# A change to a kernel

A Trainium2 kernel in raw Bass. Each change is traced through the code before it is run; then its result is given, and at the end why.

## The inputs

From the reference program:

~~~python
D_MODEL = 1024
BATCH = 1
SEQ = 256
DEPTH = 1
HEAD_DIM = 64
N_ATTN_HEADS = (D_MODEL // 2) // HEAD_DIM
ATTN_WIDTH = N_ATTN_HEADS * HEAD_DIM
MOBA_BLOCK = 256
MOBA_TOPK = 3
Q_CHUNK = 128
SGU_WIDTH = D_MODEL // 2
N_SGU_GROUPS = 8
SGU_GROUP_DIM = SGU_WIDTH // N_SGU_GROUPS
SGU_CHUNK = 128
D_FF = 4 * D_MODEL
N_MOD = 6
IN_WIDTH = 3 * ATTN_WIDTH + 2 * SGU_WIDTH + 2 * D_MODEL
EPS = 1e-6
_first_inputs = first_inputs
_narrow_inputs = first_inputs
DEPTH_2 = 2
GRID_W = 64
CTX_LEN = 256
MLA_HEADS = 8
Q_LORA = 256
KV_LORA = 128
QK_NOPE = 64
QK_ROPE = 32
V_HEAD = 64
QK_HEAD = QK_NOPE + QK_ROPE
ROPE_BASE = 10000.0
Q_BLOCK = 128
FNET_GROUPS = 4
FNET_GROUP_DIM = 64
FNET_C = FNET_GROUPS * FNET_GROUP_DIM
CONV_C = 256
CONV_W = 31
N_BRANCH = 3
PEER_HEADS = 8
N_KEYS = 128
N_EXPERTS = N_KEYS * N_KEYS
D_KEY = 128
PEER_TOPK = 16
PEER_CHUNK = 128
KV_IN = KV_LORA + QK_ROPE
REST_SPLITS = [Q_LORA, Q_LORA + FNET_C, Q_LORA + FNET_C + 2 * CONV_C]
def setup_inputs(seed=0):
    out = dict(first_inputs(seed))
    for name, value in second_inputs(seed + 1).items():
        if name != "x":
            out[name + "_2"] = value
    return out
def setup_inputs(seed=0):
    import zlib
    import numpy as np
    out = dict(_drawn_inputs(seed))
    spreads = {}
    factors = {'ctx_2': 8.0,
     'c_ctx_2': 8.0,
     'b_mod_2': 8.0,
     'g_norm1_2': 8.0,
     'g_ckv_2': 8.0,
     'w_ukv_2': 4.322,
     'g_cq_2': 8.0,
     'w_uq_2': 8.0,
     'g_qn_2': 8.0,
     'g_kn_2': 8.0,
     'b_dw_2': 8.0,
     'g_cln_2': 8.0,
     'b_cln_2': 8.0,
     'wb_attn_2': 4.219,
     'g_norm2_2': 8.0,
     'w_query_2': 3.843,
     'sub_keys_2': 3.848,
     'u_tab_2': 4.317,
     'v_tab_2': 3.868}
    for name, (base, spread) in spreads.items():
        noise = np.random.default_rng([zlib.crc32(name.encode()), seed]).standard_normal(out[name].shape)
        drawn = base * np.exp(spread * noise) if base else spread * noise
        out[name] = jnp.asarray(drawn.astype(out[name].dtype))
    for name, factor in factors.items():
        out[name] = (out[name] * factor).astype(out[name].dtype)
    return out
~~~

## The kernel

This version passes the check below. Parts that the changes do not touch are left out, as marked.

~~~python
import concourse.bass as bass
from concourse import mybir
from contextlib import ExitStack
P = 128
D = 1024
DT = D // P
SEQ = 256
TALL = 2 * SEQ
EPS = 1e-6
LAYERS = 2
HEADS1, HD1 = 8, 64
SGU_W, SGU_G = 512, 8
FF_T = 4096 // P
MH, QK, NOPE, ROPE, VH = 8, 96, 64, 32, 64
# ... lines 15 to 40 left out
def two_blocks_kernel(nc, A, out):
# ... lines 42 to 45 left out
    MUL, ADD, SUB = ALU.mult, ALU.add, ALU.subtract
    ctx = ExitStack()
    with ctx:
# ... lines 49 to 51 left out
        def sem(name):
            if name not in sems:
                sems[name] = ctx.enter_context(nc.semaphore(name))
            return sems[name]
        X = sb("X", [P, DT, TALL])
        H = sb("H", [P, DT, TALL])
# ... lines 58 to 71 left out
        cond2 = sb("cond2", [P, DT, 2])
        mod1 = sb("mod1", [P, 48])
        mod2 = sb("mod2", [P, LAYERS, 48, 2])
        onecol = sb("onecol", [P, 31])
# ... lines 76 to 78 left out
        stat = sb("stat", [P, 4, 16])
# ... lines 80 to 90 left out
        def view(at, *shape, dt=None, parts=P):
            n = 1
            for s in shape:
                n *= s
            words = n if dt is None else (n + 1) // 2
            assert at + words <= ARENA
            ap = arena[0:parts, at:at + words]
            if dt is not None:
                ap = ap.bitcast(dt)
            if len(shape) == 2:
                ap = ap.rearrange("p (a b) -> p a b", b=shape[1])
            if len(shape) == 3:
                ap = ap.rearrange("p (a b c) -> p a b c", b=shape[1], c=shape[2])
            if len(shape) == 4:
                ap = ap.rearrange("p (a b c d) -> p a b c d", b=shape[1], c=shape[2], d=shape[3])
            return ap
# ... lines 107 to 119 left out
        mrg1 = view(18944, DT, SEQ)
        sq1 = view(20992, DT, SEQ)
        mask1 = view(23040, 2, SEQ)
# ... lines 123 to 128 stand in the diff
        PT2 = view(10240, 2, 4, SEQ)
        P2 = view(12288, 16, TALL)
# ... lines 131 to 152 left out
        sqx = view(12288, DT, TALL)
# ... lines 154 to 187 left out
        chunks = []
        def chunk(name, src, kt, n):
# ... lines 190 to 233 stand in the diff
                    chunk(("zg", l, j, b), win[:, :, at:at + 512], 8, 512)
                    chunk(("wb", l, j, b), rows(A[wb][l])[:, :, j * 512:(j + 1) * 512], kt, 512)
            for j in range(2):
                chunk(("out2", l, j), rows(A["w_out_2"][l])[:, :, j * 512:(j + 1) * 512], 8, 512)
            for j in range(2):
                chunk(("wq", l, j), rows(A["w_query_2"][l])[:, :, j * 512:(j + 1) * 512], 8, 512)
        chunk_at = {c[0]: i for i, c in enumerate(chunks)}
# ... lines 241 to 244 left out
        TILES = [(l, t) for l in range(LAYERS) for t in range(QC[l] // P, TALL // P)]
        def streams(l):
            return range(QC[l] // SEQ, 2)
        ATT = [("a1", None, 0, SEQ)] + [(f"a2{l}{s}", l, s * SEQ, (s + 1) * SEQ) for l in range(LAYERS) for s in streams(l)]
# ... lines 249 to 251 left out
        def _(pe):
# ... lines 253 to 257 left out
            def bank(name, routing=False):
                b = NA + turns[1] % 2 if routing else turns[0] % NA
                turns[routing] += 1
                group[name] = [None, b]
                newest[0] = name
                if uses[b]:
                    pe.wait_ge(sem(f"bank_free{b}"), uses[b])
                uses[b] += 1
                return ps[:, b, :]
            def full(last, name=None):
                group[name or newest[0]][0] = fulls[0]
                fulls[0] += 1
                last.then_inc(sem("psum_full"), 1)
# ... lines 271 to 276 left out
            def acc_mm(o, lhs, rhs):
                n = len(lhs)
                for k in range(n):
                    last = mm(o, lhs[k], rhs[k], start=(k == 0), stop=(k == n - 1))
                return last
            def features(name, w, col, src, kt, c0, c1, m=P, first=False):
                o = bank(name)
                for k in range(kt):
                    if first:
                        h_ready(k)
                    last = mm(o[0:m, 0:c1 - c0], w[:, k, col:col + m], src[:, k, c0:c1], start=(k == 0), stop=(k == kt - 1))
                full(last)
            turned = [0]
            def turn(name, n, j):
                turned[0] += 1
                pe.wait_ge(sem("rows_copied"), turned[0])
                o = ps[:, group[name][1], :]
                for t in range(4):
                    last = pe.transpose(o[:, (4 * j + t) * n:(4 * j + t + 1) * n], yev[0:n, (j % 2) * 512 + t * P:(j % 2) * 512 + (t + 1) * P], ident[0:n, 0:n])
                if j < 11:
                    last.then_inc(sem("rows_turned"), 1)
                else:
                    full(last, name)
            def modulation(name, parts, lhs, n, these=range(12)):
                for j in these:
                    if j == 0:
                        bank(name, True)
                    w = weights((*parts, j))
                    o = bank((name, "rows", j))
                    full(acc_mm(o[0:n, :], lhs, [w[:, k, :] for k in range(8)]))
                    done_with_weights()
                    if j:
                        turn(name, n, j - 1)
# ... lines 310 to 319 stand in the diff
                    pe.wait_ge(sem("squares_added"), summed)
                for k in (0, DT - 1) if summed else range(DT):
                    pe.wait_ge(sem("squares_ready"), DT * norms[0] + k + 1)
                    last = mm(o[:, 0:c1 - c0], ones[:, :], sq[:, k, c0:c1], start=(k == 0), stop=(k == DT - 1))
# ... lines 324 to 330 stand in the diff
                ktiles = nk // P
                for i in range(16 + 5):
                    if i < 16:
                        h, t = i // 2, i % 2
                        lhs, rhs = scores_of(h, t)
                        o = bank((tag, "s", i))
                        full(mm(o[:, 0:nk], lhs, rhs, start=True, stop=True))
                    if 0 <= i - 3 < 16:
                        pe.wait_ge(sem(f"{tag}_probs"), i - 2)
                        o = bank((tag, "t", i - 3))
                        for kt in range(ktiles):
                            last = pe.transpose(o[:, kt * P:(kt + 1) * P], prob[:, i - 3, kt * P:(kt + 1) * P], ident[:, :])
                        full(last)
                    if 0 <= i - 5 < 16 and (i - 5) % 2:
                        h = (i - 5) // 2
                        pe.wait_ge(sem(f"{tag}_probsT"), 2 * h + 2)
# ... lines 347 to 358 stand in the diff
                for t in range(4):
                    if j in (2, 4):
                        if t < 2:
                            o = bank(("in1", j, t))
                            full(acc_mm(o, [H[:, k, X0 + t * P:X0 + (t + 1) * P] for k in range(8)], [w[:, k, :] for k in range(8)]))
# ... lines 364 to 369 stand in the diff
            pe.wait_ge(sem("qkv1_ready"), 10)
            attention("a1", q1, k1, lambda kt: v1[:, kt, :], PT1, P1, 0, SEQ, scores1)
            pe.wait_ge(sem("sgu_ready"), 2)
            for p in range(4):
                o = bank(("sg", p))
                for c in range(2):
                    last = mm(o[:, c * SEQ:(c + 1) * SEQ], vs1[:, c, p * P:(p + 1) * P], wsg1[:, 2 * p:2 * p + 2, :], start=True, stop=True)
                full(last)
            pe.wait_ge(sem("mix1_ready"), 12)
            wa, ws = weights("pa1"), weights("ps1")
            for n in range(DT):
                o = bank(("mg1", n))
                acc_mm(o[:, 0:SEQ], [wa[:, k, n * P:(n + 1) * P] for k in range(4)], [att1[:, k, :] for k in range(4)])
# ... lines 383 to 414 stand in the diff
                for t in range(2):
                    features(("cq", l, t), w, KV_IN + t * P, H, 8, c0, TALL)
                done_with_weights()
                w = weights(("inB", l))
                for t in range(c0 // P, 4):
                    o = bank(("zf", l, t))
                    full(acc_mm(o[:, 0:FN_C], [H[:, k, t * P:(t + 1) * P] for k in range(8)], [w[:, k, :] for k in range(8)]))
                done_with_weights()
                w = weights(("inC", l))
                for t in (0, 2, 1, 3):
                    features(("zc", l, t), w, t * P, H, 8, c0, TALL)
                done_with_weights()
                pe.wait_ge(sem("lat_squares"), 2 * l + 1)
                o = bank(("ss_ckv", l))
                full(mm(o, ones[:, :], lsq[:, 0, :], start=True, stop=True))
                pe.wait_ge(sem("lat_squares"), 2 * l + 2)
                o = bank(("ss_cq", l))
                full(acc_mm(o[:, 0:TALL - c0], [ones[:, :]] * 2, [lsq[:, 1 + k, c0:TALL] for k in range(2)]))
                pe.wait_ge(sem("zf_ready"), 4 if l == 0 else 6)
                for s in streams(l):
                    for c in range(2):
                        o = bank(("dt", l, s, c))
                        full(acc_mm(o, [zft[:, 2 * s + t, c * P:(c + 1) * P] for t in range(2)], [dft[:, t, :] for t in range(2)]))
                for s in streams(l):
                    pe.wait_ge(sem("dft_ready"), 2 * (s + 1) if l == 0 else 6)
                    o = bank(("dc", l, s))
                    for c in range(2):
                        last = acc_mm(o[:, c * SEQ:(c + 1) * SEQ], [dftc[:, 0, :], dftc[:, 1, :]],
                                      [g1f[:, 2 * s + c, 0:SEQ], g1f[:, 2 * s + c, SEQ:512]])
                    full(last)
# ... lines 445 to 447 left out
                for t in range(4):
                    o = bank(("v", l, t))
                    full(mm(o, ckvn[:, t * P:(t + 1) * P], vcols, start=True, stop=True))
                sums = bank(("hsum", l), True)
                for i in range(16 + 1):
                    if i < 16:
                        h = i % 8
                        if i < 8:
                            o = bank(("hp", l, i))
                            full(mm(o[0:NOPE, :], wkv[:, 0, h * P:h * P + NOPE], ckvn[:, :], start=True, stop=True))
# ... lines 458 to 464 left out
                    if i >= 1:
                        k = i - 1
                        a = 0 if k < 8 else c0
                        pe.wait_ge(sem("head_squares"), 16 * l + i)
                        last = mm(sums[0:16, a:TALL], onecol[0:QK, 15 - k:31 - k], hsq[:, k % 3, a:TALL], start=(k == 0), stop=(k == 15))
# ... lines 470 to 477 stand in the diff
                    full(mm(o[0:QK, 0:TALL - a], ident[0:16, k:k + 1].to_broadcast([16, QK]), hrs[:, a:TALL], start=True, stop=True))
                pe.wait_ge(sem("conv_ready"), l + 1)
                o = bank(("cmean", l))
                full(acc_mm(o[:, 0:TALL - c0], [ones[:, :]] * 2, [acc[:, c, c0:TALL] for c in range(2)]))
# ... lines 482 to 485 left out
                o = bank(("cvar", l))
                full(acc_mm(o[:, 0:TALL - c0], [ones[:, :]] * 2, [csq[:, c, c0:TALL] for c in range(2)]))
                for i in range(2, 16 + 4):
                    if i < 16:
                        spread_root(i)
                    if i >= 4 and i % 2 == 0:
                        pair = (i - 4) // 2
                        pe.wait_ge(sem("head_normed"), 16 * l + 2 * pair + 2)
                        o = bank(("hr", l, pair))
                        src = kT if pair < 4 else qT
# ... lines 496 to 503 stand in the diff
                        continue
                    def scores2(h, t):
# ... lines 506 to 509 left out
                for j in range(2):
                    for b, (k0, kt) in enumerate([(0, 4), (4, 2), (6, 2)]):
                        wz = weights(("zg", l, j, b))
                        for t in range(4):
                            features(("zg", l, j, b, t), wz, t * P, H, 8, c0, TALL)
                        done_with_weights()
                        wb = weights(("wb", l, j, b))
                        for t in range(4):
                            o = bank(("br", l, j, b, t))
                            full(acc_mm(o[:, 0:TALL - c0], [wb[:, k, t * P:(t + 1) * P] for k in range(kt)],
# ... lines 520 to 527 left out
                norm(("ss_n2", l), sqx, c0, TALL, summed=3 + l)
                mine = [t for ll, t in TILES if ll == l]
                def hidden(n, tt, first=False):
                    for a in range(2):
                        o = bank(("ht", n, a), True)
# ... lines 533 to 584 left out
                both = [weights(("wq", l, j)) for j in range(2)]
# ... lines 586 to 634 left out
        def _(sp):
            sp.dma_start(vec[:, :], A["vec"]).then_inc(sem("vec_loaded"), 16)
            sp.dma_start(ident[:, :], A["ident"]).then_inc(sem("ident_set"), 16)
# ... lines 638 to 643 left out
            sp.dma_start(X[:, :, SEQ:], A["xT"]).then_inc(sem("x_loaded"), 16)
            sp.dma_start(X[:, :, 0:SEQ], A["ctxT"]).then_inc(sem("ctx_loaded"), 16)
            sp.dma_start(mask1, A["mask"]).then_inc(sem("mask_loaded"), 16)
            sp.dma_start(wsg1, A["wsgT"]).then_inc(sem("wsg_loaded"), 16)
            for p in range(4):
                for a in range(2):
                    sp.dma_start(bsg1[64 * a:64 * a + 64, p, :], A["b_sgu"][0, 2 * p + a:2 * p + a + 1, :].to_broadcast([64, P])).then_inc(sem("bsg_loaded"), 16)
            sp.dma_start(dft[:, :, :], A["dft"]).then_inc(sem("const_loaded"), 16)
            sp.dma_start(dftc[:, :, :], A["dftc"]).then_inc(sem("const_loaded"), 16)
            sp.dma_start(ropet[:, :, :], A["rope"]).then_inc(sem("const_loaded"), 16)
            sp.dma_start(rotm[:, :], A["rotm"]).then_inc(sem("const_loaded"), 16)
            sp.dma_start(gqk[:, :], A["gqk"]).then_inc(sem("const_loaded"), 16)
            sp.dma_start(iota16[:, :], A["iota16"]).then_inc(sem("const_loaded"), 16)
            for i in range(RING, len(chunks)):
                weight(i)
                for l in range(LAYERS):
                    if chunks[i][0] == ("out2", l, 1):
                        sp.wait_ge(sem("heads_ready"), 8 * (l + 1))
                        sp.dma_start(keys, A["keys"][l]).then_inc(sem("keys_loaded"), 16)
# ... lines 663 to 666 left out
        def _(dve):
            chain = [0]
            def link(ins):
                chain[0] += 1
                ins.then_inc(sem("dve_chain"), 1)
                dve.wait_ge(sem("dve_chain"), chain[0])
            root_no = [0]
            def mean_square(name, v, n, m=P, width=TALL):
                p = full_bank(dve, name)
                link(dve.tensor_scalar(out=v, in0=p[0:m, 0:width], scalar1=1.0 / n, scalar2=EPS, op0=MUL, op1=ADD))
                dve.sem_inc(free(name), 1)
                dve.sem_inc(sem("var_ready"), 1)
            def rsqrt(v, r, tmp):
                root_no[0] += 1
                dve.wait_ge(sem("root_ready"), root_no[0])
                link(dve.reciprocal(r, r))
# ... lines 683 to 688 stand in the diff
                mean_square(name, varb[:, c0:c1], D, width=c1 - c0)
                rsqrt(varb[:, c0:c1], rstd[:, c0:c1], H[:, 0, c0:c1])
                for k in range(DT):
                    dve.tensor_tensor(out=H[:, k, c0:c1], in0=X[:, k, c0:c1], in1=rstd[:, c0:c1], op=MUL).then_inc(sem("xn_ready"), 1)
            def attention(tag, prob, nk, scale, mask):
                for i in range(16 + 1):
                    if i < 16:
                        p = full_bank(dve, (tag, "s", i))
                        if mask is not None:
                            link(dve.tensor_tensor(out=p[:, 0:nk], in0=p[:, 0:nk], in1=mask[:, i % 2, :], op=ADD))
                        link(dve.tensor_reduce(out=stat[:, 0, i:i + 1], in_=p[:, 0:nk], axis=AX.X, op=ALU.max))
                        dve.tensor_scalar(out=stat[:, 1, i:i + 1], in0=stat[:, 0, i:i + 1], scalar1=-scale, scalar2=None, op0=MUL).then_inc(sem(f"{tag}_max"), 1)
                    if i >= 1:
                        dve.wait_ge(sem(f"{tag}_exp"), i)
                        link(dve.reciprocal(stat[:, 3, i - 1:i], stat[:, 2, i - 1:i]))
                        dve.tensor_scalar(out=prob[:, i - 1, 0:nk], in0=prob[:, i - 1, 0:nk], scalar1=stat[:, 3, i - 1:i], scalar2=None, op0=MUL).then_inc(sem(f"{tag}_probs"), 1)
            dve.memset(ones[:, :], 1.0).then_inc(sem("ones_set"), 1)
            dve.memset(acts[:, :, :], 0.0)
            link(dve.memset(onecol[:, :], 0.0))
            dve.memset(onecol[:, 15:16], 1.0)
# ... lines 709 to 713 left out
            for i, name in enumerate(("c", "c_ctx_2", "c_2")):
                last = dve.tensor_scalar(out=cond[:, i, :], in0=V(name), scalar1=0.5, scalar2=None, op0=MUL)
# ... lines 716 to 719 left out
            link(dve.scalar_tensor_tensor(out=cond[:, :, :], in0=ct, scalar=1.0, in1=cond[:, :, :], op0=ADD, op1=MUL))
            link(dve.tensor_copy(cond2[:, :, :], cond[:, 1:3, :].rearrange("p a k -> p k a")))
            dve.sem_inc(sem("cond_ready"), 1)
            def modulations1():
                p = full_bank(dve, "mod1")
                link(dve.tensor_tensor(out=mod1[:, :], in0=p[:, 0:48], in1=V("b_ada"), op=ADD))
                dve.sem_inc(free("mod1"), 1)
                gate_norm(gs[:, 0, :, 0], V("g_mix"), mod1[:, 8:16], 0)
                gate_norm(gs[:, 1, :, 0], V("g_ffn"), mod1[:, 32:40], 0)
                link(dve.tensor_scalar(out=half[:, :, 0], in0=mod1[:, 16:24], scalar1=0.5, scalar2=None, op0=MUL))
# ... lines 730 to 735 stand in the diff
            rsqrt(stat[:, 1, 0:2], stat[:, 2, 0:2], stat[:, 3, 0:2])
            for c in range(2):
                last = dve.tensor_scalar(out=vs1[:, c, :], in0=vs1[:, c, :], scalar1=stat[:, 2, c:c + 1], scalar2=None, op0=MUL)
# ... lines 739 to 741 left out
            attention("a1", P1, SEQ, 1.0, mask1)
            dve.wait_ge(sem("bsg_loaded"), 128)
            for p4 in range(4):
                p = full_bank(dve, ("sg", p4))
                for c in range(2):
                    for a in range(2):
                        rr = slice(64 * a, 64 * a + 64)
                        last = dve.scalar_tensor_tensor(out=ysg1[rr, p4, c * P:(c + 1) * P], in0=p[rr, c * SEQ + a * P:c * SEQ + (a + 1) * P],
                                                        scalar=V("g_sgu")[rr, p4:p4 + 1], in1=bsg1[rr, p4, :], op0=MUL, op1=ADD)
                link(last)
                dve.sem_inc(free(("sg", p4)), 1)
                dve.tensor_tensor(out=ysg1[:, p4, :], in0=ysg1[:, p4, :], in1=u1[:, p4, :], op=MUL).then_inc(sem("mix1_ready"), 1)
            dve.wait_ge(sem("gates1"), 16)
            for t in range(DT):
                p = full_bank(dve, ("mg1", t))
                link(dve.scalar_tensor_tensor(out=mt1[:, t % 2, :, :], in0=gate1[:, t, :, :], scalar=1.0,
                                              in1=p.rearrange("p (a b) -> p a b", a=2), op0=ADD, op1=MUL))
# ... lines 759 to 766 stand in the diff
                        last = dve.scalar_tensor_tensor(out=X[:, t, a:b], in0=p[:, a - c0:b - c0], scalar=gate(t, s), in1=X[:, t, a:b], op0=MUL, op1=ADD)
                    link(last)
                    dve.sem_inc(free(name_of(t)), 1)
                    dve.sem_inc(sem("x_ready"), 1)
                    if t >= 2:
                        dve.wait_ge(sem("squares_ready"), DT * norms[0] + t)
                        last = dve.tensor_tensor(out=sq[:, 0, :], in0=sq[:, 0, :], in1=sq[:, t - 1, :], op=ADD)
                        link(last)
                dve.sem_inc(sem("squares_added"), 1)
# ... lines 776 to 782 stand in the diff
                dve.scalar_tensor_tensor(out=X[:, k, SEQ:], in0=X[:, k, SEQ:], scalar=V("g_final")[:, k:k + 1], in1=rstd[:, SEQ:],
                                         op0=MUL, op1=MUL).then_inc(sem("x_ready"), 1)
            norms[0] += 1
            def modulations2(l):
                p = full_bank(dve, ("mod2", l))
                link(dve.tensor_tensor(out=mod2[:, l, :, :], in0=p[:, 0:96].rearrange("p (a b) -> p a b", b=2),
                                       in1=V("b_mod", l).unsqueeze(2).to_broadcast([P, 48, 2]), op=ADD))
                dve.sem_inc(free(("mod2", l)), 1)
            tile_no = 0
            dve.wait_ge(sem("const_loaded"), 16 * 6)
            for l in range(LAYERS):
# ... lines 794 to 800 stand in the diff
                dve.tensor_scalar(out=lnh[:, 0:2], in0=V("g_cln", l), scalar1=0.5, scalar2=None, op0=MUL)
                dve.tensor_scalar(out=lnh[:, 2:4], in0=V("b_cln", l), scalar1=0.5, scalar2=None, op0=MUL)
                link(dve.tensor_scalar(out=half[:, :, :], in0=mod2[:, l, 16:24, :], scalar1=0.5, scalar2=None, op0=MUL))
                dve.sem_inc(sem("mod_ready"), 1)
                h_from(("ss_n1", l), 0, TALL)
                dve.wait_ge(sem("pad_clear"), l + 1)
                for c in range(2):
                    dve.wait_ge(sem("glu_parts"), 2 * l + c + 1)
                    s0 = c0 // SEQ
                    src = cth[:, c0:TALL].rearrange("p (s t) -> p s t", t=SEQ)
                    oth = cah[:, c0:TALL].rearrange("p (s t) -> p s t", t=SEQ)
                    link(dve.scalar_tensor_tensor(out=upad[:, c, s0:2, CV_W // 2:CV_W // 2 + SEQ], in0=src, scalar=1.0, in1=oth, op0=ADD, op1=MUL))
# ... lines 813 to 816 left out
                link(dve.scalar_tensor_tensor(out=ckvn, in0=ckv, scalar=V("g_ckv", l), in1=rstd[:, :], op0=MUL, op1=MUL))
                dve.sem_inc(sem("ckvn_ready"), 1)
                rsqrt(cqvar[:, c0:], cqrs[:, c0:], ltmp[:, c0:])
                for t in range(2):
                    last = dve.scalar_tensor_tensor(out=cqn[:, t, c0:], in0=cq[:, t, c0:], scalar=V("g_cq", l)[:, t:t + 1], in1=cqrs[:, c0:], op0=MUL, op1=MUL)
# ... lines 822 to 844 left out
                def rotate(pair):
                    p = full_bank(dve, ("hr", l, pair))[NOPE:QK, :].rearrange("p (e t) -> p e t", e=2)
                    two = [ROPE, 2, SEQ]
                    dst = (kT if pair < 4 else qT)[NOPE:QK, 2 * pair % 8:2 * pair % 8 + 2, SEQ:TALL]
                    tmp = rtmp[NOPE:QK, :].rearrange("p (e t) -> p e t", e=2)
                    dve.tensor_tensor(out=dst, in0=dst, in1=ropet[NOPE:QK, 0, SEQ:].unsqueeze(1).to_broadcast(two), op=MUL)
                    link(dve.tensor_tensor(out=tmp, in0=p, in1=ropet[NOPE:QK, 1, SEQ:].unsqueeze(1).to_broadcast(two), op=MUL))
                    dve.sem_inc(free(("hr", l, pair)), 1)
                    link(dve.tensor_tensor(out=dst, in0=dst, in1=tmp, op=ADD))
# ... lines 854 to 856 left out
                link(dve.tensor_scalar(out=mu[:, c0:], in0=p[:, 0:wq], scalar1=1.0 / CV_C, scalar2=None, op0=MUL))
# ... lines 858 to 865 left out
                for i in range(2, 16 + 4):
# ... lines 867 to 870 left out
                    if i == 4:
                        rsqrt(varb[:, c0:], rstd[:, c0:], mu[:, c0:])
                        link(dve.tensor_tensor(out=acc[:, :, c0:], in0=acc[:, :, c0:], in1=rstd[:, c0:].unsqueeze(1).to_broadcast([P, 2, wq]), op=MUL))
                        dve.sem_inc(sem("ln_ready"), 1)
                    if i == 9:
                        dve.wait_ge(sem("ln_tanh"), l + 1)
                        link(dve.scalar_tensor_tensor(out=br[:, 6:8, c0:], in0=csq[:, :, c0:], scalar=1.0, in1=acc[:, :, c0:], op0=ADD, op1=MUL))
                        dve.sem_inc(sem("conv_done"), 1)
# ... lines 879 to 886 stand in the diff
                        for t in range(4):
                            f = 4 * j + t
                            dve.wait_ge(sem("gates2"), 24 * l + i + 1)
                            p = full_bank(dve, ("br", l, j, b, t))
                            dst = m2[:, f, c0:] if b == 0 else br2[:, i % 2, c0:]
                            link(dve.scalar_tensor_tensor(out=dst, in0=sig2[:, i % 2, c0:], scalar=1.0, in1=p[:, 0:wq], op0=ADD, op1=MUL))
                            dve.sem_inc(free(("br", l, j, b, t)), 1)
                            dve.sem_inc(sem("gates_used"), 1)
                            if b:
                                link(dve.tensor_tensor(out=m2[:, f, c0:], in0=m2[:, f, c0:], in1=br2[:, i % 2, c0:], op=ADD))
# ... lines 897 to 899 left out
                residual(lambda t: ("out2", l, t), lambda t, s: half[:, t, s:s + 1], c0, streams(l), sqx[:, :, c0:])
                h_from(("ss_n2", l), c0, TALL)
# ... lines 902 to 988 left out
                def eight(n, i, it):
                    t0 = n * P + i * SLOTS
                    for j in range(SLOTS):
# ... lines 992 to 996 left out
                        dve.scalar_tensor_tensor(out=Us[:, j, :], in0=ps[:, b:b + 2, :].rearrange("p a b -> p (a b)"), scalar=1.0,
                                                 in1=Us[:, j, :], op0=MUL, op1=MUL, accum_out=dots[:, j:j + 1]).then_inc(sem("dots"), 1)
                        if j % QUAD == QUAD - 1:
# ... lines 1000 to 1003 left out
                            dve.tensor_tensor(out=diag, in0=gel[:, a:a + QUAD], in1=gateT[:, n % 2, bass.ds(it * SLOTS + (i * SLOTS + a), QUAD)],
                                              op=MUL).then_inc(sem("acts"), 1)
# ... lines 1006 to 1011 left out
                for step in STEPS[:-1]:
                    route(tile_no, step)
# ... lines 1014 to 1030 left out
        def _(act):
            link_no = [0]
            def link(ins):
                link_no[0] += 1
                ins.then_inc(sem("act_chain"), 1)
                act.wait_ge(sem("act_chain"), link_no[0])
            def A_(o, i, f=ACT.Copy, **kw):
                return act.activation(o, i, f, **kw)
            def evac(name, o, m=slice(0, P), width=None, f=ACT.Copy, **kw):
# ... lines 1040 to 1050 stand in the diff
                nroot[0] += 1
                act.wait_ge(sem("var_ready"), nroot[0])
                A_(o, v, ACT.Sqrt).then_inc(sem("root_ready"), 1)
            def modulate(which, nh, mod, shift, ss, c0, nmod):
                act.wait_ge(sem("mod_ready"), nmod)
                for k in range(DT):
                    act.wait_ge(sem("xn_ready"), DT * (nh - 1) + k + 1)
                    for s in ss:
                        cs = slice(max(c0, s * SEQ), (s + 1) * SEQ)
                        gi = 0 if mod is mod1 else s
                        bias = mod[:, shift + k:shift + k + 1] if mod is mod1 else mod[:, nmod - 2, shift + k, s:s + 1]
                        last = A_(H[:, k, cs], H[:, k, cs], ACT.Identity, bias=bias, scale=gs[:, which, k, gi:gi + 1])
                    last.then_inc(sem("h_ready"), 1)
            def attention(tag, prob, pt, dst, nk, scale, done):
                kts = nk // P
                for i in range(16 + 5):
                    if i < 16:
                        act.wait_ge(sem(f"{tag}_max"), i + 1)
                        p = full_bank(act, (tag, "s", i))
                        link(A_(prob[:, i, 0:nk], p[:, 0:nk], ACT.Exp, bias=stat[:, 1, i:i + 1], scale=scale, accum_out=stat[:, 2, i:i + 1]))
# ... lines 1071 to 1078 left out
                    if 0 <= i - 5 < 16 and (i - 5) % 2:
                        h = (i - 5) // 2
                        r = slice(64 * (h % 2), 64 * (h % 2) + 64)
# ... lines 1082 to 1091 stand in the diff
                    if j >= 2:
                        act.wait_ge(sem("rows_turned"), 11 * modulations + j - 1)
                    link(evac((name, "rows", j), yev[0:n, (j % 2) * 512:(j % 2 + 1) * 512], m=slice(0, n)))
                    act.sem_inc(free((name, "rows", j)), 1)
                    act.sem_inc(sem("rows_copied"), 1)
            act.wait_ge(sem("cond_half"), 1)
            A_(condt[:, :], cond[:, :, :].rearrange("p a b -> p (a b)"), ACT.Tanh).then_inc(sem("cond_tanh"), 1)
            rows("mod1", 1)
# ... lines 1100 to 1106 stand in the diff
                    if j in (2, 4) and t >= 2:
                        continue
                    name = ("in1", j, t)
# ... lines 1110 to 1124 left out
                    if j < 3:
                        act.sem_inc(sem("qkv1_ready"), 1)
                    if j == 4:
# ... lines 1128 to 1147 stand in the diff
            nh = 2
            for l in range(LAYERS):
                c0 = QC[l]
                wq = TALL - c0
                if l == 0:
# ... lines 1153 to 1159 stand in the diff
                A_(lsq[:, 0, :], ckv, ACT.Square).then_inc(sem("lat_squares"), 1)
                act.sem_inc(free(("ckv", l)), 1)
# ... lines 1162 to 1182 left out
                root(varb[:, :], rstd[:, :])
                root(cqvar[:, c0:], cqrs[:, c0:])
# ... lines 1185 to 1194 left out
                for i in range(16):
# ... lines 1196 to 1199 left out
                    if i >= 3:
                        act.wait_ge(sem("squares_summed"), 15 * l + i - 2)
# ... lines 1202 to 1209 stand in the diff
                root(varb[:, c0:], rstd[:, c0:])
                act.wait_ge(sem("ln_ready"), l + 1)
                for c in range(2):
# ... lines 1213 to 1221 stand in the diff
                i = 0
                for j in range(2):
# ... lines 1224 to 1231 left out
                squares(c0, TALL, sqx)
                root(varb[:, c0:], rstd[:, c0:])
                nh += 1
                modulate(1, nh, mod2, 24, streams(l), c0, 2 + l)
                mine = [t for ll, t in TILES if ll == l]
                s4 = sc.rearrange("p (h q) k -> p h q k", q=2)
                def route(n, step):
                    if step == "residue":
# ... lines 1240 to 1243 left out
                    elif step in ("scores 0", "scores 1"):
                        act.wait_ge(sem("hs_ready"), n + 1)
                        a = int(step[-1])
# ... lines 1247 to 1303 left out
        @block.gpsimd
        def _(pool):
# ... lines 1306 to 1311 stand in the diff
                for e in (0, SEQ + CV_W // 2):
                    last = pool.memset(upad[:, :, :, e:e + CV_W // 2], 0.0)
                last.then_inc(sem("pad_clear"), 1)
                for tt in [t for ll, t in TILES if ll == l]:
# ... lines 1316 to 1318 left out
                    def gather(table, dst, used, arrived, it, c):
                        pool.wait_ge(sem(used), it * SEG + (t0 + QUAD * (c + 1)))
                        pool.sem_inc(sem("pool_paced"), 1)
                        for j in range(QUAD):
                            s = QUAD * (c % 2) + j
                            off = bass.IndirectOffsetOnAxis(idl[:, c % 4, j:j + 1], 0)
                            pool.indirect_dma_start(dst[:, s, :], None, table, off).then_inc(sem(f"{arrived}{s}"), 16)
# ... lines 1326 to 1329 left out
                    def sixteen(it, last_one):
                        for c in range(4):
                            if not (last_one and c == 3):
                                indices(it, c + 1)
                                gather(A["u_tab"], Us, "dots", "u_arrived", it, c + 1)
                            gather(A["v_tab"], Vs, "outputs", "v_arrived", it, c)
                    pool.wait_ge(sem("idx_ready"), n + 1)
                    indices(0, 0)
                    gather(A["u_tab"], Us, "dots", "u_arrived", 0, 0)
# ... lines 1339 to 1343 left out
def kernel(**inputs):
# ... lines 1345 to 1371 left out
    both = np.concatenate([np.cos(w), np.sin(w)], axis=1)
# ... lines 1373 to 1394 left out
    A = {}
    for name, a in arrays.items():
        A[name] = nc.dram_tensor(f"in_{name}", a.shape, mybir.dt.from_np(a.dtype), kind="ExternalInput").ap()
# ... lines 1398 to 1402 left out
~~~

## The check

Each version is built for the chip and then run in the instruction-level simulator with its race detector on. The run must end, and the outputs must be finite and agree with the reference within bounds. A version can fail by a data race, a semaphore race, a deadlock, NaN or inf, wrong values, a read of memory that it has not written, or a refusal by the build. The simulator fills memory that was never written with NaN and refuses most reads of bytes that still belong to an earlier tile. The race detector takes semaphore waits and drains, with what follows from them, as order. Queue order serves between TensorE's matmuls and transposes, except in the row-tile case below; on another engine it does not order a compute instruction's write after an earlier compute instruction's read, whatever the distance. It also counts as data races, when nothing orders them, two engines on one PSUM bank and 32-partition quadrant, reads included; two matmuls from different row tiles of one tiling mode into one bank and quadrant; and two Pool instructions in which different Q7 cores both read or both write the same 16 partitions, the cores being counted from each operand's start partition. A wait on an engine's compute instruction covers its earlier compute instructions. Most reads of SBUF or PSUM bytes last written under another tensor's name are refused, padding included.

## Change 1, to the kernel above

~~~diff
--- before.py
+++ after.py
@@ -123,6 +123,9 @@
         mt1 = view(23552, 2, 2, SEQ)
         ff1 = view(0, FF_T, SEQ)
         ssg1 = stat[:, 0, 0:2]
+        modw = view(24576, 2, 4, 512)
+        def products(b, s):
+            return H[:, 4 * b + 2 * s:4 * b + 2 * s + 2, 0:SEQ]
         kT = view(0, MH, TALL, parts=QK)
         qT = view(4096, MH, TALL, parts=QK)
         vtok = view(8192, 4, 512)
@@ -190,44 +193,31 @@
             chunks.append((name, src, kt, n))
         def rows(ap):
             return ap.rearrange("(k p) n -> p k n", p=P)
-        ahead = {"n1": [(0, 0)], "merge": [(0, 4)], "n2": [(0, 5)], "n3": [(0, j) for j in range(6, 12)],
-                 ("n1", 0): [(1, 0)], "projected": [(1, 1), (1, 2), (1, 3)]}
-        for n, i in enumerate((4, 9, 14)):
-            ahead["a1", i] = [(0, 1 + n)]
-            ahead["norm", i] = [(1, 4 + n)]
-        ahead["a200", 4], ahead["a200", 9], ahead["a200", 14] = [(1, 7)], [(1, 8)], [(1, 9)]
-        ahead["a201", 6], ahead["a201", 13] = [(1, 10)], [(1, 11)]
-        def chunks_ahead(*steps):
-            for step in steps:
-                for l, j in ahead.get(step, ()):
-                    chunk(("mod", l, j), rows(A["w_mod_2"][l])[:, :, j * 512:(j + 1) * 512], 8, 512)
+        ahead = {"n3": [23]}
+        for j in range(8):
+            ahead["in1", j + 1] = [j]
+            ahead["ffb", j] = [15 + j]
+            if j:
+                ahead["ffa", j] = [7 + j]
         for j in range(12):
             chunk(("ada", j), rows(A["w_ada"][0])[:, :, j * 512:(j + 1) * 512], 8, 512)
-        chunks_ahead("n1")
         for j in range(9):
             chunk(("in1", j), rows(A["w_in"][0])[:, :, j * 512:(j + 1) * 512], 8, 512)
-        chunks_ahead(*[("a1", i) for i in range(21)])
         chunk("pa1", rows(A["w_proj_attn"][0]), 4, 1024)
         chunk("ps1", rows(A["w_proj_sgu"][0]), 4, 1024)
-        chunks_ahead("merge")
         for j in range(2):
             chunk(("out1", j), rows(A["w_out"][0])[:, :, j * 512:(j + 1) * 512], 8, 512)
-        chunks_ahead("n2")
         for j in range(8):
             chunk(("ffa", j), rows(A["w_ff1"][0])[:, :, j * 512:(j + 1) * 512], 8, 512)
         for j in range(8):
             chunk(("ffb", j), rows(A["w_ff2"][0])[:, :, j * P:(j + 1) * P], 32, P)
-        chunks_ahead("n3")
         for l in range(LAYERS):
-            chunks_ahead(("n1", l))
             win = rows(A["w_in_2"][l])
             chunk(("inA", l), win[:, :, 0:COL_ZF], 8, COL_ZF)
             chunk(("inB", l), win[:, :, COL_ZF:COL_ZC], 8, FN_C)
             chunk(("inC", l), win[:, :, COL_ZC:COL_ZG], 8, 512)
             chunk(("ukv", l), rows(A["w_ukv_2"][l]), 1, MH * P)
             chunk(("uq", l), rows(A["w_uq_2"][l]), 2, MH * QK)
-            if l == 0:
-                chunks_ahead("projected", *[("norm", i) for i in range(20)], *[(f"a20{s}", i) for s in range(2) for i in range(21)])
             for j in range(2):
                 for b, (wb, kt) in enumerate([("wb_attn_2", 4), ("wb_fnet_2", 2), ("wb_conv_2", 2)]):
                     at = COL_ZG + b * D + j * 512
@@ -310,10 +300,20 @@
                     if j == 11:
                         turn(name, n, 11)
             def run_ahead(step):
-                for l, j in ahead.get(step, ()):
-                    modulation(("mod2", l), ("mod", l), [cond2[:, k, :] for k in range(8)], 2, [j])
+                for m in ahead.get(step, ()):
+                    l, j = m // 12, m % 12
+                    name = ("mod2", l)
+                    if j == 0:
+                        bank(name, True)
+                    pe.wait_ge(sem("products_ready"), m + 1)
+                    o = bank((name, "rows", j))
+                    full(acc_mm(o[0:2, :], [onecol[:, 15 - s:17 - s] for s in range(2)], [products(m % 2, s) for s in range(2)]))
+                    if j:
+                        turn(name, 2, j - 1)
+                    if j == 11:
+                        turn(name, 2, 11)
             norms, made = [0], [0]
-            def norm(name, sq, c0, c1, summed=False, step=None):
+            def norm(name, sq, c0, c1, summed=False):
                 o = bank(name)
                 last = None
                 if summed:
@@ -324,7 +324,6 @@
                 full(last)
                 norms[0] += 1
                 made[0] += 1
-                run_ahead(step)
             def h_ready(k):
                 pe.wait_ge(sem("h_ready"), DT * (made[0] - 1) + k + 1)
             def attention(tag, q, k, v, pt, prob, qcols, nk, scores_of):
@@ -347,12 +346,11 @@
                         o = bank((tag, "o", h))
                         full(acc_mm(o[:, 0:SEQ], [v(kt)[:, (h // 2) * P:(h // 2 + 1) * P] for kt in range(ktiles)],
                                     [pt[:, h % 2, kt, :] for kt in range(ktiles)]))
-                    run_ahead((tag, i))
             pe.wait_ge(sem("ones_set"), 1)
             pe.wait_ge(sem("cond_ready"), 1)
             pe.wait_ge(sem("ident_set"), 16)
             modulation("mod1", ("ada",), [cond[:, 0, k:k + 1] for k in range(8)], 1)
-            norm("ss_n1", sq1, 0, SEQ, step="n1")
+            norm("ss_n1", sq1, 0, SEQ)
             X0 = SEQ
             for j in range(9):
                 w = weights(("in1", j))
@@ -364,6 +362,7 @@
                     else:
                         features(("in1", j, t), w, t * P, H, 8, X0, TALL, first=(j + t == 0))
                 done_with_weights()
+                run_ahead(("in1", j))
             def scores1(h, t):
                 r = slice((h % 2) * HD1, (h % 2) * HD1 + HD1)
                 return q1[r, h // 2, t * P:(t + 1) * P], k1[r, h // 2, :]
@@ -383,32 +382,34 @@
                 full(acc_mm(o[:, SEQ:], [ws[:, k, n * P:(n + 1) * P] for k in range(4)], [ysg1[:, k, :] for k in range(4)]))
             done_with_weights()
             done_with_weights()
-            run_ahead("merge")
             pe.wait_ge(sem("merged1"), DT)
             for j in range(2):
                 w = weights(("out1", j))
                 for t in range(4):
                     features(("out1", 4 * j + t), w, t * P, mrg1, 8, 0, SEQ)
                 done_with_weights()
-            norm("ss_n2", sq1, 0, SEQ, summed=1, step="n2")
+            norm("ss_n2", sq1, 0, SEQ, summed=1)
             for j in range(8):
                 w = weights(("ffa", j))
                 for t in range(4):
                     features(("ffa", 4 * j + t), w, t * P, H, 8, X0, TALL, first=(j + t == 0))
                 done_with_weights()
+                run_ahead(("ffa", j))
             pe.wait_ge(sem("ff_ready"), FF_T)
             for n in range(DT):
                 w = weights(("ffb", n))
                 features(("ffb", n), w, 0, ff1, FF_T, 0, SEQ)
                 done_with_weights()
-            norm("ss_n3", sq1, 0, SEQ, summed=2, step="n3")
+                run_ahead(("ffb", n))
+            norm("ss_n3", sq1, 0, SEQ, summed=2)
             made[0] -= 1
+            run_ahead("n3")
             pe.wait_ge(sem("const_loaded"), 16 * 6)
             pe.wait_ge(sem("sel_ready"), 1)
             tile_no = 0
             for l in range(LAYERS):
                 c0 = QC[l]
-                norm(("ss_n1", l), sqx, 0, TALL, step=("n1", l))
+                norm(("ss_n1", l), sqx, 0, TALL)
                 w = weights(("inA", l))
                 features(("ckv", l), w, 0, H, 8, 0, TALL, first=True)
                 features(("kr", l), w, NOPE, H, 8, 0, TALL, m=QK)
@@ -470,8 +471,6 @@
                         if k < 15:
                             last.then_inc(sem("squares_summed"), 1)
                 full(last, ("hsum", l))
-                if l == 0:
-                    run_ahead("projected")
                 def spread_root(k):
                     a = 0 if k < 8 else c0
                     o = bank(("hb", l, k))
@@ -496,8 +495,6 @@
                         for e in range(2):
                             last = mm(o[0:QK, e * SEQ:(e + 1) * SEQ], rotm[:, :], src[:, (2 * pair + e) % 8, SEQ:TALL], start=True, stop=True)
                         full(last)
-                    if l == 0:
-                        run_ahead(("norm", i))
                 pe.wait_ge(sem("heads_ready"), 8 * (l + 1))
                 for tag, al, q0, nk in ATT:
                     if al != l:
@@ -683,6 +680,22 @@
                 link(dve.scalar_tensor_tensor(out=tmp, in0=r, scalar=-0.5, in1=r, op0=MUL, op1=MUL))
                 link(dve.tensor_tensor(out=tmp, in0=tmp, in1=v, op=MUL))
                 link(dve.scalar_tensor_tensor(out=r, in0=tmp, scalar=1.5, in1=r, op0=ADD, op1=MUL))
+            def multiply(m):
+                if m >= 2:
+                    dve.wait_ge(sem("rows_copied"), 12 + m - 1)
+                for k in range(DT):
+                    if k % 4 == 0:
+                        dve.wait_ge(sem(f"modw_arrived{k // 4}"), 16 * (m + 1))
+                    w = modw[:, k // 4, k % 4, :].rearrange("p (a b) -> p a b", b=SEQ)
+                    for s in range(2):
+                        if k == 0:
+                            last = dve.tensor_scalar(out=products(m % 2, s), in0=w, scalar1=cond2[:, k, s:s + 1], scalar2=None, op0=MUL)
+                        else:
+                            last = dve.scalar_tensor_tensor(out=products(m % 2, s), in0=w, scalar=cond2[:, k, s:s + 1], in1=products(m % 2, s), op0=MUL, op1=ADD)
+                    link(last)
+                    if k % 4 == 3:
+                        dve.sem_inc(sem("modw_used"), 1)
+                dve.sem_inc(sem("products_ready"), 1)
             def gate_norm(dst, gvec, scale, s):
                 dve.scalar_tensor_tensor(out=dst, in0=scale, scalar=1.0, in1=gvec, op0=ADD, op1=MUL)
             def h_from(name, c0, c1):
@@ -730,6 +743,8 @@
                 dve.sem_inc(sem("mod_ready"), 1)
             modulations1()
             h_from("ss_n1", SEQ, TALL)
+            for m in range(8):
+                multiply(m)
             dve.wait_ge(sem("vs_squares"), 1)
             link(dve.tensor_scalar(out=stat[:, 1, 0:2], in0=ssg1, scalar1=1.0 / SGU_W, scalar2=EPS, op0=MUL, op1=ADD))
             dve.sem_inc(sem("var_ready"), 1)
@@ -759,8 +774,9 @@
                 dve.sem_inc(free(("mg1", t)), 1)
                 dve.tensor_tensor(out=mrg1[:, t, :], in0=mt1[:, t % 2, 0, :], in1=mt1[:, t % 2, 1, :], op=ADD).then_inc(sem("merged1"), 1)
             norms = [1]
-            def residual(name_of, gate, c0, ss, sq):
+            def residual(name_of, gate, c0, ss, sq, before=lambda t: None):
                 for t in range(DT):
+                    before(t)
                     p = full_bank(dve, name_of(t))
                     for s in ss:
                         a, b = s * SEQ, (s + 1) * SEQ
@@ -776,7 +792,9 @@
                 norms[0] += 1
             residual(lambda t: ("out1", t), lambda t, s: half[:, t, 0:1], SEQ, [1], sq1)
             h_from("ss_n2", SEQ, TALL)
-            residual(lambda t: ("ffb", t), lambda t, s: mod1[:, 40 + t:41 + t], SEQ, [1], sq1)
+            for m in range(8, 16):
+                multiply(m)
+            residual(lambda t: ("ffb", t), lambda t, s: mod1[:, 40 + t:41 + t], SEQ, [1], sq1, lambda t: multiply(16 + t))
             mean_square("ss_n3", varb[:, SEQ:], D, width=SEQ)
             rsqrt(varb[:, SEQ:], rstd[:, SEQ:], H[:, 0, SEQ:])
             for k in range(DT):
@@ -794,7 +812,8 @@
                 c0 = QC[l]
                 wq = TALL - c0
                 if l == 0:
-                    modulations2(l)
+                    for both in range(LAYERS):
+                        modulations2(both)
                 for s in range(2):
                     gate_norm(gs[:, 0, :, s], V("g_norm1", l), mod2[:, l, 8:16, s], s)
                     gate_norm(gs[:, 1, :, s], V("g_norm2", l), mod2[:, l, 32:40, s], s)
@@ -879,8 +898,6 @@
                 for tag, al, q0, nk in ATT:
                     if al == l:
                         attention(tag, P2, nk, QK ** -0.5, None)
-                if l + 1 < LAYERS:
-                    modulations2(l + 1)
                 i = 0
                 for j in range(2):
                     for b in range(3):
@@ -1040,11 +1057,12 @@
                 p = full_bank(act, name)
                 return A_(o, p[m, 0:width] if width else p[m, :], f, **kw)
             xs = [0]
-            def squares(c0, c1, dst):
+            def squares(c0, c1, dst, step=None):
                 for k in range(DT):
                     if xs[0]:
                         act.wait_ge(sem("x_ready"), DT * (xs[0] - 1) + k + 1)
                     A_(dst[:, k, c0:c1] if dst is sqx else dst[:, k, :], X[:, k, c0:c1], ACT.Square).then_inc(sem("squares_ready"), 1)
+                    run_ahead((step, k))
                 xs[0] += 1
             nroot = [0]
             def root(v, o):
@@ -1082,10 +1100,9 @@
                         link(evac((tag, "o", h), dst(h)[r], m=r, width=SEQ))
                         act.sem_inc(free((tag, "o", h)), 1)
                         act.sem_inc(sem(done), 1)
-                    run_ahead((tag, i))
             def run_ahead(step):
-                for l, j in ahead.get(step, ()):
-                    rows(("mod2", l), 2, [j])
+                for m in ahead.get(step, ()):
+                    rows(("mod2", m // 12), 2, [m % 12])
             def rows(name, n, these=range(12)):
                 for j in these:
                     modulations = 0 if name == "mod1" else 1 + name[1]
@@ -1100,7 +1117,6 @@
             act.wait_ge(sem("x_loaded"), 16)
             squares(SEQ, TALL, sq1)
             root(varb[:, SEQ:], rstd[:, SEQ:])
-            run_ahead("n1")
             modulate(0, 1, mod1, 0, [1], SEQ, 1)
             for j in range(9):
                 for t in range(4):
@@ -1128,20 +1144,21 @@
                         link(A_(vsq1[:, t, :], vs1[:, t, :], ACT.Square, accum_out=ssg1[:, t:t + 1]))
                         if t == 1:
                             act.sem_inc(sem("vs_squares"), 1)
-                            root(stat[:, 1, 0:2], stat[:, 2, 0:2])
                     if j > 4:
                         act.sem_inc(sem("gates1"), 1)
+                run_ahead(("in1", j))
+            root(stat[:, 1, 0:2], stat[:, 2, 0:2])
             attention("a1", P1, PT1, lambda h: att1[:, h // 2, :], SEQ, 1.0, "mix1_ready")
-            run_ahead("merge")
             squares(SEQ, TALL, sq1)
             root(varb[:, SEQ:], rstd[:, SEQ:])
-            run_ahead("n2")
             modulate(1, 2, mod1, 24, [1], SEQ, 1)
             for t in range(FF_T):
                 link(evac(("ffa", t), ff1[:, t, :], width=SEQ, f=ACT.Relu))
                 act.sem_inc(free(("ffa", t)), 1)
                 A_(ff1[:, t, :], ff1[:, t, :], ACT.Square).then_inc(sem("ff_ready"), 1)
-            squares(SEQ, TALL, sq1)
+                if t % 4 == 3:
+                    run_ahead(("ffa", t // 4))
+            squares(SEQ, TALL, sq1, "ffb")
             root(varb[:, SEQ:], rstd[:, SEQ:])
             run_ahead("n3")
             tile_no = 0
@@ -1153,7 +1170,6 @@
                     act.wait_ge(sem("ctx_loaded"), 16)
                 squares(0, TALL, sqx)
                 root(varb[:, :], rstd[:, :])
-                run_ahead(("n1", l))
                 nh += 1
                 modulate(0, nh, mod2, 0, [0, 1], 0, 2 + l)
                 link(evac(("ckv", l), ckv))
@@ -1202,8 +1218,6 @@
                     link(A_(hsq[m, i % 3, a:], p[m, 0:TALL - a], ACT.Square))
                     act.sem_inc(free(("hp", l, i)), 1)
                     act.sem_inc(sem("head_squares"), 1)
-                if l == 0:
-                    run_ahead("projected")
                 root(hvar, hrs)
                 act.wait_ge(sem("centred"), l + 1)
                 A_(csq[:, :, c0:], acc[:, :, c0:], ACT.Square).then_inc(sem("conv_squares"), 1)
@@ -1213,9 +1227,6 @@
                     last = A_(acc[:, c, c0:], acc[:, c, c0:], ACT.Identity, scale=lnh[:, c:c + 1], bias=lnh[:, 2 + c:3 + c])
                 link(last)
                 A_(csq[:, :, c0:], acc[:, :, c0:], ACT.Tanh).then_inc(sem("ln_tanh"), 1)
-                if l == 0:
-                    for i in range(2, 16 + 4):
-                        run_ahead(("norm", i))
                 for tag, al, q0, nk in ATT:
                     if al == l:
                         attention(tag, P2, PT2, lambda h: br[:, h // 2, q0:q0 + SEQ], nk, QK ** -0.5, "att_ready")
@@ -1306,6 +1317,12 @@
             pool.wait_ge(sem("wsg_loaded"), 16)
             pool.affine_select(out=wsg1, in_=wsg1, compare_op=ALU.is_ge, fill=0.0, base=0,
                                pattern=[[0, SGU_G], [1, P]], channel_multiplier=-1).then_inc(sem("sgu_ready"), 1)
+            for m in range(12 * LAYERS):
+                for e in range(2):
+                    if m:
+                        pool.wait_ge(sem("modw_used"), 2 * m + e - 1)
+                    src = A["w_mod_2"][m // 12].rearrange("(k p) n -> p k n", p=P)
+                    pool.dma_start(modw[:, e, :, :], src[:, 4 * e:4 * e + 4, m % 12 * 512:(m % 12 + 1) * 512]).then_inc(sem(f"modw_arrived{e}"), 16)
             tile_no = 0
             for l in range(LAYERS):
                 pool.wait_ge(sem("h_ready"), DT * (3 + 2 * l))
~~~

### Trace

1. The hunks, in order.
 - Views: `modw = view(24576, 2, 4, 512)`, and `products(b, s)` on `H[:, 4b+2s:4b+2s+2, 0:SEQ]`.
 - Chunk list: the "mod" chunks leave the weight ring, and `ahead` is rebuilt with m = 0..23.
 - PE `run_ahead`: waits `products_ready`, then two matmuls with `onecol`; its calls move to in1, ffa, ffb and n3, and the norm, attention, merge and projected calls go.
 - DVE: `multiply(m)` is new; it is called for 0..7, 8..15, and 16..23 inside `residual`. Both `modulations2` run at l == 0.
 - ACT: `rows` calls move; `root(stat...)` moves behind the in1 loop.
 - Pool: 48 DMAs into `modw`, on `modw_arrived0/1` and `modw_used`.

2. Coverage of m. `ahead["in1", j + 1] = [j]` gives in1 1..8 m = 0..7; ffa 1..7 gives 8..14; ffb 0..7 gives 15..22; n3 gives 23. All 24 occur once, in rising order, on both PE and ACT. Key `(None, k)` from `squares` without a step is absent, so it does nothing.

3. Space. `mt1` takes 23552 + 1024 = 24576 words, so `modw` begins right behind it and ends at 28672. ARENA and views 107 to 119 and 131 to 152 are left out; the printed layer-1 views end at or below 24576. Of the printed layer-2 views `P2` ends at 12288 + 8192 = 20480. No printed view overlaps.

4. Is the arithmetic right? `modw[p, e, kk, n]` holds row (4e+kk)·128 + p, columns m%12·512 onward. `multiply` takes `modw[:, k // 4, k % 4, :]` times `cond2[:, k, s:s + 1]`, summed over eight k. The partition sum is the matmul: s=0 uses `onecol[:, 15:17]` = (1, 0), s=1 uses `onecol[:, 14:16]` = (0, 1). Row 0 gets s=0 and row 1 gets s=1, the second matmul adding zero to row 0 with start only on the first. This equals the old product with `cond2[:, k, :]`. The moving operand is [128, 2, 256] against an output [2, 512], one 2 KiB bank; `wsg1[:, 2 * p:2 * p + 2, :]` is a moving operand of the same form.

5. Is `onecol` set before PE reads it at m = 0? Formerly the printed readers came after `sel_ready`. Both memsets stand early on DVE; `products_ready` is incremented after `link(last)` waits on `dve_chain`, and a wait on an engine's compute instruction covers its earlier compute instructions. PE waits `products_ready` 1. Ordered.

6. `multiply` itself. Each k issues two instructions on disjoint products, then `link(last)`. The next k reads both products behind a chain wait that covers both. The Trainium skill's VectorE page warns that the pipeline drain does not make a same-engine read-after-write safe; the chain semaphore supplies the order here. All operands start at partition 0 and the scalar is [P, 1].

7. The modw ring. Pool: m=0 waits nothing; m=1, e=0 waits `modw_used` 1, e=1 waits 2; m=23, e=1 waits 46. DVE raises it at k=3 and k=7, so half 0 of m is released at 2m+1 and half 1 at 2m+2. The required values 2(m+1)+e-1 = 2m+e+1 match. Can two DMAs share one arrival semaphore in flight? The DMA skill page warns that an early completion can fill the count. Each half has its own semaphore, and its next DMA is issued only after DVE consumed the former; `16 * (m + 1)` is exact.

8. Products slot reuse. `multiply(m)` with m ≥ 2 waits `rows_copied` 12 + m - 1. mod1 gives 12 and rows m-2 brings it to 12 + (m-1). That copy follows the PE matmul of m-2, so slot m%2 is no longer being read. m=2 needs 13, m=23 needs 34.

9. Does the in1 stage deadlock? DVE finishes `multiply(7)` before looking at `vs_squares`; that needs rows 5, which ACT makes after in1 6. With `root(stat...)` still at j=4, ACT would wait for `var_ready` while DVE waited for rows. The diff puts `root` behind the loop: ACT reaches rows 7 first, which needs `products_ready` 8, and `multiply(7)` needs only rows 5. The cycle is open. Root numbering stays n1, stat, n2, n3.

10. ffa and ffb. `multiply(15)` needs rows 13, made after ffa 6; ACT's ffa evacuation waits for DVE through PE's `products_ready` waits, and up to ffa 6 those ask for products made before `multiply(15)`. In `residual`, t=0 runs `multiply(16)`, needing rows 14 (ffa 7). PE's ffb 0 then uses m=15, already made. For t=3: `multiply(19)` needs rows 17, made by ACT at squares k=2, after `x_ready` of t=2, which DVE gave before. PE for m=17 needs `multiply(17)`, from t=1. At t=7: `multiply(23)` needs rows 21 at k=6. `squares_ready` at t needs square k=t-1, hence rows of k=t-2, m = 13+t, whose product came at t-3. Everything points backward.

11. n3. PE finishes m=22, then `norm("ss_n3")`, then m=23. ACT does `root`, fed by the norm, then rows 23. DVE gives `var_ready` before entering `modulations2`. Consistent.

12. yev and turns. `turn` m-1 waits `rows_copied` 12+m, which is rows m-1. For rows j ≥ 2 ACT waits 11·modulations + j - 1, the turn of j-2 performed at m-1 on PE. At m=12 (j=0) no such wait exists: could the write to yev hit the reads of turns 10 and 11? ACT first waits for the rows bank of m=12, whose matmul follows those turns on PE; matmuls complete in order by the TensorE skill page, so the wait covers them.

13. Routing banks. mod1 takes the first, mod2 0 the second, mod2 1 the first again after `free("mod1")`. `hsum` 0 needs the second, freed by `modulations2(0)`. Both run before `h_from(("ss_n1", 0)...)`. Ring chunk order equals PE consumption order with the mod chunks gone.

14. H columns 0:SEQ. In layer 1 printed accesses use SEQ onward; `rsqrt` scratch is `H[:, 0, SEQ:]`. The first full-width write, in `h_from(("ss_n1", 0), 0, TALL)`, comes after DVE waited for `("mod2", 1)`, full only after matmul 23. Closed. Pool's later `upad` memset waits `h_ready` 24, which lies behind the same point, as does any layer-2 writer fed by h.

15. Forecast: no fault in the printed lines. The riskiest new access is DVE's write to `products` while PE may still read the slot, closed by `dve.wait_ge(sem("rows_copied"), 12 + m - 1)`; next is the ACT and DVE circle in the in1 stage, closed by the moved `root`. What remains is the unprinted arena size and views. A pass is expected.

Verdict before the run: it passes the check (chance of passing: 80 in 100).

### Result

The version passed the check.

## Why change 1 passed

A near version deadlocked:

~~~text
DeadlockException: Deadlock detected!
simulate(): machine quiescent with 10 timeline(s) still parked — deadlock:
  Core 0: PE waits for ACT, ACT waits for PE.
  The program has branches, so an instruction said to be still to come may never run.
  Core 0: PE is stuck at I-2742 (EventSemaphore, just before kernel.py:533): bank_free6 (Sem125) is 1 and must be >= 2. ACT I-18061 (EventSemaphore, just before kernel.py:1053) would add 1, but comes 29 instructions after I-18012, where ACT is stuck; 28 more instructions would add to it.
[cut]
~~~

From that version to this one:

~~~diff
--- before.py
+++ after.py
@@ -812,5 +812,7 @@
                 c0 = QC[l]
                 wq = TALL - c0
-                modulations2(l)
+                if l == 0:
+                    for both in range(LAYERS):
+                        modulations2(both)
                 for s in range(2):
                     gate_norm(gs[:, 0, :, s], V("g_norm1", l), mod2[:, l, 8:16, s], s)
~~~

The easiest place to break is the routing bank that holds `("mod2", 1)`. In `run_ahead`, m = 12 calls `bank(name, True)`. Routing turns alternate: mod1, mod2 0, mod2 1, `("hsum", 0)`, then, on the printed calls, `o = bank(("ht", n, a), True)`. So mod2 1 reuses mod1's bank, and the first `ht` of layer 0 needs that bank again. The rule is in the code: `pe.wait_ge(sem(f"bank_free{b}"), uses[b])`, with the release in `dve.sem_inc(free(("mod2", l)), 1)`.

`for both in range(LAYERS):` under `if l == 0:` releases both banks before layer 0 uses them.

The near version called `modulations2(l)`, so mod2 1 would be released only when DVE began layer 1, which lies behind layer 0's routing. Its message fits: `bank_free6` is 1 (likely mod1's release) and must be 2. The stuck wait is likely the `ht` one; NA and the lines behind `ht` are left out. The message names a later ACT instruction as one that would add 1, with 28 more that would; DVE's missing release is likely among them, but is not named.

Before the change, `modulations2(l + 1)` after layer 0's attention gave the release in time. The new kernel drops that call, so the loop must replace it.

On a chip. No chip run of this version is shown, and a pass in the simulator leaves that open.

The trace in hindsight. Step 13 decided it: it follows mod2 1 onto mod1's bank and puts both `modulations2` calls before `h_from(("ss_n1", 0)...)`. It stops at `hsum`, though; the next taker of mod2 1's bank, `ht`, is not named, so the wait that stalled the near version was not traced. Steps 9 and 10 recount correctly: `multiply(7)` waits for 18 copies, `multiply(23)` for 34. Step 3 rested on the left-out ARENA and views, and the result settles that space doubt for the build. The ordering doubts of steps 7, 8 and 12 are settled for the simulator only.

To carry over. When a producer is moved earlier and takes a bank from an alternating pair, follow that pair to the next taker after it and check that the consumer's release comes before that taker's wait, here in an earlier layer than the data is used.
